# A change to a kernel

A Trainium2 kernel in raw Bass. Each change is traced through the code before it is run; then its result is given, and at the end why.

## The inputs

From the reference program:

~~~python
D_MODEL = 1024
BATCH = 1
SEQ = 256
DEPTH = 2
HEAD_DIM = 64
NA_HEADS = 8
DIFF_HEADS = 4
GQA_Q_HEADS = 8
GQA_KV_HEADS = 2
BRANCH_WIDTH = 512
N_BRANCHES = 3
D_FF = 2816
GRID_W = 64
NA_WIN_ROWS = 8
NA_WIN_COLS = 16
WINDOW = 128
BLOCK = 128
T5_BUCKETS = 32
T5_MAX_DIST = 128
T5_HEADS = DIFF_HEADS + GQA_Q_HEADS
NEG_INF = -1e30
EPS = 1e-6
PROJ_SPLITS = (
    NA_HEADS * HEAD_DIM, NA_HEADS * HEAD_DIM, NA_HEADS * HEAD_DIM,
    DIFF_HEADS * 2 * HEAD_DIM, DIFF_HEADS * 2 * HEAD_DIM, DIFF_HEADS * 2 * HEAD_DIM,
    GQA_Q_HEADS * HEAD_DIM, GQA_KV_HEADS * HEAD_DIM, GQA_KV_HEADS * HEAD_DIM,
)
W_IN_COLS = sum(PROJ_SPLITS)
PROJ_OFFSETS = tuple(sum(PROJ_SPLITS[:i + 1]) for i in range(len(PROJ_SPLITS) - 1))
CHUNK = 64
N_MEM = 256
N_A_LAYERS = DEPTH // 2
N_B_LAYERS = DEPTH - N_A_LAYERS
MAIN_WIDTH = 3 * D_MODEL // 4
MEM_WIDTH = D_MODEL // 4
MIX_WIDTH = MAIN_WIDTH + MEM_WIDTH
HG_HEAD_DIM = 128
HG_HEADS = MAIN_WIDTH // HG_HEAD_DIM
MEM_HEADS = 4
def setup_inputs(seed=0):
    out = dict(first_inputs(seed))
    for name, value in second_inputs(seed + 1).items():
        if name != "x":
            out[name + "_2"] = value
    return out
def setup_inputs(seed=0):
    import zlib
    import numpy as np
    out = dict(_drawn_inputs(seed))
    spreads = {}
    factors = {'b_gate': 8.0,
     'na_rpb': 3.627,
     'diff_subln_g': 3.693,
     'gqa_sink': 8.0,
     'ffn1_norm_2': 4.724,
     'mix_norm_2': 3.891,
     'mem_norm_2': 8.0,
     'mem_q_gain_2': 8.0,
     'mem_k_gain_2': 8.0,
     'hgrn_o_gain_2': 5.566,
     'fox_q_gain_2': 25.037,
     'kv_norm_2': 8.0,
     'fox_f_bias_2': 5.952,
     'fox_k_gain_2': 21.96,
     'ffn2_norm_2': 5.561}
    for name, (base, spread) in spreads.items():
        noise = np.random.default_rng([zlib.crc32(name.encode()), seed]).standard_normal(out[name].shape)
        drawn = base * np.exp(spread * noise) if base else spread * noise
        out[name] = __import__('jax').numpy.asarray(drawn.astype(out[name].dtype))
    for name, factor in factors.items():
        out[name] = (out[name] * factor).astype(out[name].dtype)
    return out
~~~

## The kernel

This version passes the check below. Parts that the changes do not touch are left out, as marked.

~~~python
import math
from contextlib import ExitStack
import numpy as np
import concourse.bass as bass
from concourse import mybir
F32 = mybir.dt.float32
F32R = mybir.dt.float32r
ALU = mybir.AluOpType
ACT = mybir.ActivationFunctionType
AX_X = mybir.AxisListType.X
P = 128
D_MODEL = 1024
# ... lines 13 to 17 left out
TT = SEQ // P
HD = 64
EPS = 1e-6
SCALE = HD ** -0.5
# ... lines 22 to 27 left out
C_ID, C_BLK, C_PRE, C_ONE, C_NAM, C_SEG, C_LEFT, C_HM, C_CAUS, C_HOT, C_GM, C_END = np.cumsum(
    [0, P, P, P, P, GRID_W, 7 * P, P, 7 * HD, TT * SEQ, 512, 512]).tolist()
R_NORM, R_FINAL, R_FFN1, R_MIX, R_MEM, R_KV, R_FFN2 = 0, 48, 56, 72, 88, 104, 112
R_BG, R_LB, R_HG, R_SUB, R_MQ, R_MK, R_FQ, R_FK, R_FB, R_BOTH, R_EPS = 0, 48, 54, 55, 57, 59, 61, 62, 63, 64, 72
def constants():
# ... lines 33 to 35 left out
    c[:, C_BLK:C_BLK + P] = r[:, None] // HD == r[None, :] // HD
    t0, t = r[:, None], r[None, :]
    for n in range(7):
# ... lines 39 to 42 left out
        if n < 6:
            m = (t0 // (2 * w) == t // (2 * w)) & ((t0 // w) % 2 == 0) & right
            c[:, C_HM + n * HD:C_HM + (n + 1) * HD] = np.where(t0 < HD, m[:, :HD], m[:, HD:])
    c[:, C_HM + 6 * HD:C_HM + 7 * HD] = np.tile(np.eye(HD), (2, 1))
# ... lines 47 to 91 left out
def mixed_transformer(nc, A, C, out):
# ... lines 93 to 113 left out
    MIX_UNITS = ([("na", j, j * P) for j in range(4)] + [("diff", 4 + j, (4 + j) * P) for j in range(4)]
                 + [("gqa", 8 + j, 8 * P + (j // 2) * HD) for j in range(4)])
# ... lines 116 to 132 left out
        before = [("sums", j - 1, 0)] if j else []
# ... lines 134 to 163 left out
    with ExitStack() as ctx:
# ... lines 165 to 189 left out
        lamp = sb("lamp", [P, DEPTH, 4, HD])
# ... lines 191 to 196 left out
        qn = nc.alloc_sbuf_tensor_at("qn", [P, 2, SEQ], F32, offset=qn_base)
        hll = nc.alloc_sbuf_tensor_at("hll", [P, 2, TT, P], F32R, offset=qn_base)
        relb = sb("relb", [32, 12])
        base = nc.sbuf_base
        sb("arena", [P, ARENA // 4])
        base = (base + 31) // 32 * 32
        def at(name, off, shape, dt=F32):
            n = 4
            for s in shape[1:]:
                n *= s
            assert off + n <= ARENA - 32, (name, off + n)
            return nc.alloc_sbuf_tensor_at(name, shape, dt, offset=base + off)
        K = 1024
        natl = at("natl", 0, [P, 2, TT, D_MODEL])
        hot = at("hot", 16 * K, [P, 1024])
        t5s = at("t5s", 20 * K, [P, 512])
        rpbp = at("rpbp", 22 * K, [P, DEPTH, P])
        hm = at("hm", 24 * K, [P, DEPTH, KT, 2 * SEQ], F32R)
        gmr = at("gmr", 56 * K, [16, P])
        gmem = at("gmem", 57 * K, [P, 16])
        qm = at("qm", 64 * K, [P, DEPTH, 2, SEQ])
        junk = at("junk", 68 * K, [P, D_MODEL])
        diag = at("diag", 72 * K, [P, 4, P])
        rstdm = at("rstdm", 74 * K, [P, SEQ])
        ssq = at("ssq", 81 * K, [P, 4])
        sqw = at("sqw", 56 * K, [P, 2, SEQ])
        rstdf = at("rstdf", 58 * K, [P, SEQ])
        onat = at("onat", 0, [P, TT, D_MODEL])
        act = at("act", 0, [P, FT, 2 * SEQ], F32R)
        qk = at("qk", 0, [P, 12, 2, SEQ])
        ymix = at("ymix", 0, [P, 12, 2 * SEQ], F32R)
        kdup = at("kdup", 24 * K, [P, 2, SEQ])
        vnat = at("vnat", 26 * K, [P, TT, 9 * P])
        gates = at("gates", 35 * K, [P, 24, SEQ])
        Lmix = at("Lmix", 59 * K, [P, 2, 2, TT, SEQ])
        PTmix = at("PTmix", 67 * K, [P, 2, 2, TT, SEQ])
        mrg = at("mrg", 59 * K, [P, KT, 2 * SEQ], F32R)
        biasr = at("biasr", 75 * K, [P, 4, 3 * P])
        hkq = at("hkq", 0, [P, 2, 6, SEQ])
        hk, hq = hkq[:, 0], hkq[:, 1]
        hg = at("hg", 12 * K, [P, 6, SEQ])
        hnat = at("hnat", 18 * K, [P, 2, TT, 2 * P])
        hlf = at("hlf", 22 * K, [P, 2, 2, SEQ])
        hqm = at("hqm", 26 * K, [P, 2, SEQ])
        hX = at("hX", 28 * K, [P, 2, 8, SEQ])
        hlh = at("hlh", 46 * K, [P, 2, 2, P], F32R)
# ... lines 243 to 250 stand in the diff
        yh = at("yh", 56 * K, [P, KT, 2 * SEQ], F32R)
        Lh = at("Lh", 72 * K, [P, 2, 2, TT, SEQ])
        PTh = at("PTh", 80 * K, [P, 2, 2, TT, SEQ])
        fq = at("fq", 0, [P, 6, SEQ])
        fg = at("fg", 6 * K, [P, 6, SEQ])
        fqm = at("fqm", 12 * K, [P, 2, SEQ])
        yf = at("yf", 14 * K, [P, KT, 2 * SEQ], F32R)
        Lf = at("Lf", 30 * K, [P, 2, 2, TT, SEQ])
        PTf = at("PTf", 38 * K, [P, 2, 2, TT, SEQ])
        fk = at("fk", 46 * K, [P, 6, SEQ])
        fv = at("fv", 52 * K, [P, TT, 6 * P])
        fb = at("fb", 58 * K, [P, TT, 12, SEQ])
        fz = at("fz", 84 * K, [P, 3, SEQ])
        fdn = at("fdn", 45 * K, [P, TT, 12])
        hkv = at("hkv", 58 * K, [P, KT, 2 * SEQ], F32R)
        caus = at("caus", 82 * K, [P, TT, SEQ])
        ps = ctx.enter_context(nc.psum_tensor("ps", [P, 8, 512], F32))
        ident, blk, pre, one = (cst[:, c:c + P] for c in (C_ID, C_BLK, C_PRE, C_ONE))
        gain = lambda tile, row: cols[:, tile, row:row + 1]
        raw_in = [sem(f"raw_in{i}") for i in range(RING)]
        hi_done, lo_done = sem("hi_done"), sem("lo_done")
        slot_done = sem("slot_done")
        acc_copied = sem("acc_copied")
        summed = sem("summed")
        acc_free = sem("acc_free")
        z_post = sem("z_post")
        gate_done = sem("gate_done")
        x_ready = sem("x_ready")
        sq_ready, sum_done, rstd_ready = sem("sq_ready"), sem("sum_done"), sem("rstd_ready")
        final_rstd = sem("final_rstd")
        h_hi, h_lo = sem("h_hi"), sem("h_lo")
        merged = sem("merged")
        silu_done, prod_ready = sem("silu_done"), sem("prod_ready")
        act_hi, act_lo = sem("act_hi"), sem("act_lo")
        down_done = sem("down_done")
        filled = [sem(f"filled{i}") for i in range(8)]
        drained = [sem(f"drained{i}") for i in range(8)]
        l_ready, p_exp, p_ready = sem("l_ready"), sem("p_exp"), sem("p_ready")
        y_hi, y_lo = sem("y_hi"), sem("y_lo")
        qn_sq, qn_rs, qn_done = sem("qn_sq"), sem("qn_rs"), sem("qn_done")
        f_gate, lf_done = sem("f_gate"), sem("lf_done")
        hx_ready, hs_ready = sem("hx_ready"), sem("hs_ready")
        ho_sq, ho_rs, ho_n = sem("ho_sq"), sem("ho_rs"), sem("ho_n")
        hl_hi, seg_ready = sem("hl_hi"), sem("seg_ready")
        hs_half, hn_rs, hn_mul, hg_mul = sem("hs_half"), sem("hn_rs"), sem("hn_mul"), sem("hg_mul")
        bias_in = [sem(f"bias_in{i}") for i in range(4)]
# ... lines 297 to 324 left out
        for c in (0, HD):
# ... lines 326 to 397 left out
        def _(pool):
# ... lines 399 to 409 left out
            pool.dma_start(lamp[:, :, :, :], bass.AP(lam.tensor, 0, [[0, P], [4 * HD, DEPTH], [HD, 4], [1, HD]])).then_inc(vec_in, 16)
# ... lines 411 to 423 left out
            for kind, *arg in PLAN:
                if kind == "mix":
                    l = arg[0]
                    for u, (what, j, _) in enumerate(MIX_UNITS):
                        for c in range(1 if what == "diff" else 2):
# ... lines 429 to 432 left out
                            if what == "na":
# ... lines 434 to 442 left out
                                tt(tile, tile, bass.AP(mask.tensor, mask.offset, [mask.ap[0], [0, 6], [1, GRID_W]]), ALU.add)\
# ... lines 444 to 464 left out
        def _(pe):
            n = Place()
            mm = nc.tensor.matmul
# ... lines 468 to 472 left out
            def statistics():
# ... lines 474 to 477 left out
                if what == "both":
                    mm(ps[:, 4, 0:SEQ], one, sqw[:, 0, :], start=True, stop=True)
                    mm(ps[:, 4, SEQ:], one, sq[:, 0, :], start=True, stop=True).then_inc(filled[4], 1)
                else:
                    last = mm(ps[:, 4, 0:SEQ], one, sq[:, 0, :], start=True, stop=True)
                    if what == "values":
                        for t in range(TT):
                            last = mm(ps[:, 4, SEQ + t:SEQ + t + 1], sq[:, 0, t * P:(t + 1) * P], one[:, 0:1], start=True, stop=True)
# ... lines 486 to 491 left out
            def upper(dst, r, col, rhs, first):
                mm(dst, whi[:, r, col:col + P], rhs, start=first, stop=False, skip_group_check=True)
            def lower(dst, r, col, rhs, last):
                return mm(dst[:, 0:SEQ], wlo[:, r, col:col + P], rhs[:, 0:SEQ], start=False, stop=last, skip_group_check=True)
            def product(dsts, r, cols_, rhs, first, last):
                for dst, col in zip(dsts, cols_):
                    upper(dst, r, col, rhs, first)
                for dst, col in zip(dsts, cols_):
                    ins = lower(dst, r, col, rhs, last)
                return ins
# ... lines 502 to 506 left out
            def narrow(ks, g, i, rhs, bank=None, ends=(0, KT - 1)):
                one_bank = bank is not None or i >= 2
                for k in ks:
                    for nt in range(2):
# ... lines 511 to 513 left out
                        mm(dst, whi[:, g % RING, w], rhs[:, k, 0:SEQ], start=first, stop=False, skip_group_check=True)
                        mm(dst, whi[:, g % RING, w], rhs[:, k, SEQ:], start=False, stop=False, skip_group_check=True)
                        last = mm(dst, wlo[:, g % RING, w], rhs[:, k, 0:SEQ], start=False, stop=k == ends[1], skip_group_check=True)
                return last
            def token_slot(g, e, bank, src, hooks=None, waits=None):
                weights(g)
                acc_bank(e)
                for k in range(KT):
# ... lines 522 to 524 left out
                    for t in range(TT):
                        dst = ps[:, bank, t * SEQ:(t + 1) * SEQ]
                        hi, lo = (src[:, k, b + t * P:b + (t + 1) * P] for b in (0, SEQ))
                        mm(dst, hi, w_hi, start=k == 0 and t == 0, stop=False, skip_group_check=True)
                        mm(dst, hi, w_lo, start=False, stop=False, skip_group_check=True)
                        last = mm(dst, lo, w_hi, start=False, stop=k == KT - 1, skip_group_check=True)
# ... lines 531 to 593 left out
            def qk_norm(src=qn, b=7):
# ... lines 595 to 597 left out
                mm(ps[:, b, :], blk, src[:, :, :].rearrange("p a n -> p (a n)"), start=True, stop=True).then_inc(filled[b], 1)
            def unit_steps(units, L, PT, queries, keys, values, ready, together=False):
                turned, value_fill = {}, {}
                u0 = n.u
                def mid(k):
                    if together:
                        weighted(k - 2)
                    if k < len(units):
                        ready(k)
                        for c, b in enumerate(unit_banks(units[k][0], k)[0]):
                            fill(b)
                            for a in range(TT):
                                rows_ = slice(HD * c, HD * c + HD)
                                last = mm(ps[:, b, a * SEQ:(a + 1) * SEQ],
                                          queries(k)[rows_, (1 - a) * P:(2 - a) * P], keys(k)[rows_, :],
                                          start=True, stop=True)
                            last.then_inc(filled[b], 1)
                def weighted(u):
                    if 0 <= u < len(units):
# ... lines 617 to 622 left out
                        for c in range(1 if kind == "diff" else 2):
                            m = P if kind == "diff" else HD
                            col = v + (0 if kind == "gqa" else m * c)
                            for t in range(TT):
                                last = mm(ps[m * c:m * c + m, bank, 0:SEQ], values(u)[:, t, col:col + m], PT[:, u % 2, c, t, :],
# ... lines 628 to 647 left out
            for kind, *arg in PLAN:
                if kind == "start":
# ... lines 650 to 679 left out
                    def token_factors():
# ... lines 681 to 684 left out
                        mm(ps[:, 3, :], one, diag[:, :, :].rearrange("p a n -> p (a n)"), start=True, stop=True).then_inc(filled[3], 1)
                    def later_vectors():
# ... lines 687 to 692 left out
                        mm(ps[0:12, 5, :], relb[:, :], hot[0:32, 0:512], start=True, stop=True).then_inc(filled[5], 1)
# ... lines 694 to 704 left out
                elif kind == "ffn":
                    duo(n.g, n.e, h, h_in, 6)
                    if n.f == 0:
                        pe.wait_ge(mk_sq, 1)
                        for l, b in enumerate((7, 5)):
                            fill(b)
                            mm(ps[:, b, :], blk, qm[:, l].rearrange("p a n -> p (a n)"), start=True, stop=True).then_inc(filled[b], 1)
# ... lines 712 to 800 left out
                elif kind == "branch":
                    for s in range(6):
# ... lines 803 to 806 left out
                        if s == 1:
                            for b in range(2):
                                fill(4 + b)
                                pe.wait_ge(ho_sq, n.o + 1)
                                mm(ps[:, 4 + b, :], one, Lmix[:, 0].rearrange("p c a n -> p (c a n)")[:, 512 * b:512 * b + 512],
# ... lines 812 to 816 left out
                        for nt in range(4):
                            dst = ps[:, 2 * ((n.e + s) % 2) + nt // 2, (nt % 2) * SEQ:(nt % 2 + 1) * SEQ]
                            for k in range(4):
                                w = slice(k * 512 + nt * P, k * 512 + (nt + 1) * P)
                                r = (n.g + s) % RING
                                mm(dst, whi[:, r, w], ymix[:, y0 + k, 0:SEQ], start=k == 0, stop=False)
                                mm(dst, whi[:, r, w], ymix[:, y0 + k, SEQ:], start=False, stop=False)
                                last = mm(dst, wlo[:, r, w], ymix[:, y0 + k, 0:SEQ], start=False, stop=k == 3)
# ... lines 825 to 882 left out
                elif kind == "hgrn":
                    e0 = n.e
                    turn_fill, cross_fill, sums_fill = {}, {}, {}
                    def head(what, hh, t):
                        if what == "turn":
                            pe.wait_ge(lf_done, hh // 2 + 1)
                            fill(2)
                            for t in range(TT):
                                last = nc.tensor.transpose(ps[:, 2, t * P:(t + 1) * P],
                                                           hlf[:, hh // 2 % 2, hh % 2, t * P:(t + 1) * P], ident)
                            last.then_inc(filled[2], 1)
                            turn_fill[hh] = n.fill[2]
                        elif what == "decay":
                            pe.wait_ge(drained[2], turn_fill[hh])
                            pe.wait_ge(seg_ready, 1)
                            def decays(dst, t_, rhs):
                                mm(dst, hlh[:, hh % 2, t_, :], rhs, start=True, stop=False)
                                return mm(dst, hll[:, hh % 2, t_, :], rhs, start=False, stop=True)
                            for t_ in range(TT):
                                fill(4 + t_)
                                if t == 0:
                                    last = decays(ps[:, 4 + t_, :], t_, hseg[:, 0:512])
                                else:
                                    decays(ps[:, 4 + t_, 0:3 * P], t_, hseg[:, 512:7 * P])
                                    last = decays(ps[:, 4 + t_, 3 * P:], t_, hseg[:, (7 + t_) * P:(8 + t_) * P])
                                last.then_inc(filled[4 + t_], 1)
                        elif what == "scores":
                            for t_ in t:
                                pe.wait_ge(hx_ready, 2 * hh + 2)
                                fill(6 + t_)
                                for lv in range(7):
                                    for b in (t_ * P, t_ * P + HD):
                                        k_ = q_ = hX[:, hh % 2, lv, b:b + HD]
                                        if lv == 6:
                                            k_, q_ = hk[:, hh, b:b + HD], hq[:, hh, b:b + HD]
                                        mm(ps[b - t_ * P:b - t_ * P + HD, 6 + t_, lv * HD:(lv + 1) * HD], k_, q_, start=True, stop=True)
                                b = t_ * P
                                mm(ps[0:HD, 6 + t_, 7 * HD:], hX[:, hh % 2, 6, b:b + HD], hX[:, hh % 2, 6, b + HD:b + P],
                                   start=True, stop=True).then_inc(filled[6 + t_], 1)
                        elif what == "cross":
                            pe.wait_ge(hx_ready, 2 * hh + 2)
                            fill(2)
                            mm(ps[:, 2, SEQ:SEQ + P], hX[:, hh % 2, 7, 0:P], hX[:, hh % 2, 7, P:], start=True, stop=True)\
                                .then_inc(filled[2], 1)
                            cross_fill[hh] = n.fill[2]
                        elif what == "sums":
                            pe.wait_ge(summed, e0 + 3 * (hh // 2) + 3)
                            pe.wait_ge(hs_ready, hh + 1)
                            pe.wait_ge(drained[2], cross_fill[hh])
                            b = sums_bank(hh)
                            fill(b)
                            sums_fill[hh] = b, n.fill[b]
                            rows_ = [hnat[:, hh // 2 % 2, t, hh % 2 * P:(hh % 2 + 1) * P] for t in range(TT)]
# ... lines 936 to 945 stand in the diff
                            b = norm_bank(hh)
                            b_, f_ = sums_fill[2 * hh + 1]
                            pe.wait_ge(drained[b_], f_)
                            fill(b)
                            mm(ps[:, b, :], one, root[:, :, :].rearrange("p a n -> p (a n)"), start=True, stop=True).then_inc(filled[b], 1)
                    q1 = n.q + 1
                    mid, end, mem_fill = unit_steps(MEM_UNITS, Lh, PTh, lambda k: hqm[:, k, :], lambda k: memk[:, 0, k, :],
                                          lambda k: memv[:, 0], lambda k: pe.wait_ge(qn_done, q1))
                    def turn_at(s, p):
                        for what, z in hgrn_order(s)[p]:
                            if what == "mid":
                                mid(z)
                            elif what == "end":
                                end(z)
                            else:
                                for w in head_work(z):
                                    if w != LAST_NORM:
                                        head(*w)
                    narrow_duo(n.g, h, h_in, 6)
                    for s in range(2, 13):
                        if s == 2:
                            qk_norm()
                        hooks = {2 * p + 1: (lambda p=p: turn_at(s, p)) for p in range(3)}
                        if s in (2, 5, 8):
                            token_slot(n.g + s, n.e + s, s % 2, h, hooks)
                        else:
                            narrow_slot(n.g + s, n.e + s, s, h, hooks)
                        turn_at(s, 3)
                    n.g += 13
                    n.e += 13
                    n.u += 2
                elif kind == "kv":
                    e0 = n.e
                    duo(n.g, n.e, hkv, h_in, 6)
                    for s in range(2, 7):
                        def between():
                            if s in (3, 5):
                                qk_norm(qn if s == 3 else sq[:, 6:8, :])
                        if 3 <= s < 6:
                            token_slot(n.g + s, n.e + s, 2 * ((n.e + s) % 2), hkv, {3: between})
                        else:
                            slot(n.g + s, n.g + s, n.e + s, n.e + s, hkv, nts=(1,) if s == 6 else (0, 1), hooks={3: between})
                    n.g += 7
                    n.e += 7
                elif kind == "fox":
                    q0 = n.q
                    turned_fill, av_fill = {}, {}
                    def scores(u):
# ... lines 994 to 998 left out
                        for c in range(2):
                            rows_ = slice(HD * c, HD * c + HD)
                            fill(4 + c)
                            mm(ps[:, 4 + c, 0:SEQ], queries[rows_, P:], keys[rows_, :], start=True, stop=True)
                            m = SEQ if what == "mem" else P
                            mm(ps[:, 4 + c, SEQ:SEQ + m], queries[rows_, 0:P], keys[rows_, 0:m], start=True, stop=True)\
# ... lines 1005 to 1016 left out
                    def values(u):
# ... lines 1018 to 1025 left out
                        for c in range(2):
                            o = ps[HD * c:HD * c + HD, 2, 0:SEQ]
                            col = slice(j * P + HD * c, j * P + HD * c + HD)
                            pt = PTf[:, u % 2, c].rearrange("p t q -> p (t q)")
                            mm(o, v_[:, 0, col], pt[:, 0:SEQ], start=True, stop=False, skip_group_check=True)
                            m = 0 if what == "mem" else P
                            last = mm(o[:, m:], v_[:, 1, col], pt[:, SEQ:2 * SEQ - m], start=False, stop=True, skip_group_check=True)
# ... lines 1033 to 1075 left out
        def _(act_e):
# ... lines 1077 to 1150 left out
            def qk_roots(dst=qn, b=7):
                n.use(b)
                flat = dst[:, :, :].rearrange("p a n -> p (a n)")
                rsqrt(flat, [(flat, ps[:, b, :])], HD, [b], qn_rs)
# ... lines 1155 to 1209 left out
            for kind, *arg in PLAN:
# ... lines 1211 to 1275 left out
                elif kind == "ffn":
# ... lines 1277 to 1303 left out
                    if n.f == 0:
                        load_roots()
                        for l, b in enumerate((7, 5)):
                            n.use(b)
                            act_e.wait_ge(filled[b], n.fill[b])
                            fn(qm[:, l].rearrange("p a n -> p (a n)"), ps[:, b, :], ACT.Ln, bias=epsc[:, 0:1], scale=1.0 / HD)\
# ... lines 1310 to 1317 left out
                    if arg[0] == 6:
# ... lines 1319 to 1326 left out
                        for d, b in roots:
                            act_e.wait_ge(filled[b], n.use(b))
                            fn(d[:, :, :].rearrange("p a n -> p (a n)"), ps[:, b, :], ACT.Ln, bias=epsc[:, 0:1],
                               scale=1.0 / HD).then_inc(drained[b], 1)
# ... lines 1331 to 1437 left out
                elif kind == "hgrn":
# ... lines 1439 to 1484 left out
                    for s in range(13):
# ... lines 1486 to 1515 left out
                        if s == 1:
# ... lines 1517 to 1519 left out
                            fn(qn[:, :, :].rearrange("p a n -> p (a n)"), ps[:, b, :], ACT.Ln, bias=epsc[:, 0:1],
                               scale=1.0 / HD).then_inc(drained[b], 1)
# ... lines 1522 to 1557 left out
                elif kind == "fox":
# ... lines 1559 to 1599 left out
                    for s in range(7):
# ... lines 1601 to 1608 left out
                        elif s == 2:
                            load_roots()
                            for d, b in ((qn, 3), (sq[:, 6:8, :], 7)):
                                act_e.wait_ge(filled[b], n.use(b))
                                fn(d[:, :, :].rearrange("p a n -> p (a n)"), ps[:, b, :], ACT.Ln, bias=epsc[:, 0:1],
                                   scale=1.0 / HD).then_inc(drained[b], 1)
# ... lines 1615 to 1647 left out
        def _(dve):
            n = Place()
            v = nc.vector
            def link(ins):
                n.link += 1
                ins.then_inc(dve_link, 1)
# ... lines 1654 to 1662 left out
            def add_up(dst, c, e, er, cr=None, scaled=True, root=None):
                dve.wait_ge(acc_copied, c + 1)
                v.tensor_tensor(dst, acc(er), accT[:, (c if cr is None else cr) % 2], ALU.add).then_inc(summed, 1)
# ... lines 1666 to 1684 left out
            def sum_squares(j, weighted=False):
                n.squares += 1
                dve.wait_ge(sq_ready, n.squares)
                if weighted:
                    for i in range(2):
                        k = 2 * j + i
                        if j == 0:
                            ins = v.tensor_scalar(sqw[:, i, :], sq[:, k, :], gain(1, R_BOTH + k), None, ALU.mult)
                        else:
                            ins = v.scalar_tensor_tensor(sqw[:, i, :], sq[:, k, :], gain(1, R_BOTH + k), sqw[:, i, :], ALU.mult, ALU.add)
                    link(ins)
                    if j == 3:
                        v.tensor_tensor(sqw[:, 0, :], sqw[:, 0, :], sqw[:, 1, :], ALU.add)
                if j:
                    link(v.tensor_tensor(sq[:, 0:2, :], sq[:, 0:2, :], sq[:, 2 * j:2 * j + 2, :], ALU.add))
                if j == 3:
                    v.tensor_tensor(sq[:, 0, :], sq[:, 0, :], sq[:, 1, :], ALU.add).then_inc(sum_done, 1)
# ... lines 1702 to 1709 left out
            def unit_steps(units, L, y, ytile, layer=0, together=False):
                turned, logits_fill = {}, {}
                def mid(k):
                    if together and 0 <= k - 2 < len(units):
                        n.use(unit_banks(units[k - 2][0], k - 2)[2])
                    if k < len(units):
                        kind, j, _ = units[k]
                        banks = unit_banks(kind, k)[0]
                        for c, b in enumerate(banks):
# ... lines 1719 to 1725 left out
                            if kind == "mem":
                                link(v.tensor_reduce(m, src, AX_X, ALU.max, negate=True))
# ... lines 1728 to 1740 left out
                            for a in range(TT):
                                ins = v.tensor_tensor_reduce(L[:, k % 2, c, a, :], src[:, a, :], toeplitz(r, a), -SCALE, 3e38,
                                                             ALU.add, ALU.min, m[:, a:a + 1])
                            ins.then_inc(drained[b], 1)
# ... lines 1745 to 1752 left out
                def end(k):
# ... lines 1754 to 1759 left out
                    if k < len(units):
# ... lines 1761 to 1768 left out
                        if kind == "gqa":
                            link(v.tensor_tensor(sm, sm, esnk[:, k % 2], ALU.add))
# ... lines 1771 to 1773 left out
                        for c in range(1 if kind == "diff" else 2):
                            for a in range(TT):
                                ins = v.tensor_scalar(L[:, k % 2, c, a, :], L[:, k % 2, c, a, :], r[:, c, a:a + 1], None, ALU.mult)
                        if kind == "diff":
                            link(ins)
                            for a in range(TT):
                                ins = v.scalar_tensor_tensor(L[:, k % 2, 0, a, :], L[:, k % 2, 1, a, :], r[:, 1, a:a + 1],
                                                             L[:, k % 2, 0, a, :], ALU.mult, ALU.add)
                        ins.then_inc(p_ready, 1)
# ... lines 1783 to 1793 left out
            def small_vectors():
                lam4 = lamp[:, :, :, :].rearrange("p l (a b) n -> p l a b n", b=2)
                for l in range(DEPTH):
                    link(v.tensor_tensor(lam4[:, l, :, 0, :], lam4[:, l, :, 0, :], lam4[:, l, :, 1, :], ALU.mult))
                    link(v.tensor_reduce(lamw[:, l, 0:2], lam4[:, l, :, 0, :], AX_X, ALU.add))
# ... lines 1799 to 1807 left out
                link(v.tensor_scalar(both, both, EPS, None, ALU.add))
# ... lines 1809 to 1819 left out
                link(v.tensor_scalar(lbc[:, 3, :], lbc[:, 2, :], -1.0, 1.0, ALU.mult, ALU.add))
                for l in range(DEPTH):
                    lam_init = 0.8 - 0.6 * math.exp(-0.3 * l)
                    link(v.tensor_tensor(lamw[:, l, 4:5], lamw[:, l, 3:4], lamw[:, l, 2:3], ALU.subtract))
                    link(v.tensor_scalar(lamw[:, l, 4:5], lamw[:, l, 4:5], -lam_init, None, ALU.add))
            for kind, *arg in PLAN:
                if kind == "start":
# ... lines 1827 to 1848 left out
                    v.tensor_tensor(memk[:, 0], acc(0), accT[:, 0], ALU.add).then_inc(summed, 1)
# ... lines 1850 to 1881 left out
                    v.scalar_tensor_tensor(t5s[0:12, :], ps[0:12, 5, :], 1.0 / SCALE, hot[0:12, 512:1024],
                                           ALU.mult, ALU.add).then_inc(t5_done, 1)
# ... lines 1884 to 1900 left out
                elif kind == "ffn":
# ... lines 1902 to 1924 left out
                    if arg[0] == 6:
                        dve.wait_ge(fz_log, 3)
                        v.tensor_tensor_scan(fz[:, 0, :], fz[:, 2, :], fz[:, 1, :], 0.0, ALU.add, ALU.subtract).then_inc(fl_ready, 1)
# ... lines 1928 to 1931 left out
                    def gate_rows(heads):
                        for hh in heads:
                            ins = v.scalar_tensor_tensor(fb[:, 0, hh, :], fb[:, 1, hh, :], fdn[:, 1, hh:hh + 1], caus[:, 0, :],
                                                         ALU.subtract, ALU.add)
                        link(ins)
                        for hh in heads:
                            v.scalar_tensor_tensor(fb[:, 1, hh, 0:P], fb[:, 1, hh, 0:P], fdn[:, 0, hh:hh + 1], caus[:, 1, 0:P],
                                                   ALU.subtract, ALU.add)
# ... lines 1940 to 1943 left out
                    for s in range(FT // 2):
# ... lines 1945 to 1963 left out
                        if arg[0] == 4 and 1 <= s <= 4:
                            dve.wait_ge(final_rstd, 1)
                            for k in (2 * s - 2, 2 * s - 1):
                                ins = v.scalar_tensor_tensor(xT[:, k, :], xT[:, k, :], gain(0, R_FINAL + k), rstdf[:, :],
                                                             ALU.mult, ALU.mult)
                            ins.then_inc(x_ready, 1)
                            n.x += 1
                        if s in (5, 10):
                            dve.wait_ge(x_ready, n.x + 2 * (s // 5) - 2)
                            pair = (s // 5 * 2 - 2, s // 5 * 2 - 1)
                            for j in pair:
# ... lines 1975 to 1981 left out
                                link(v.scalar_tensor_tensor(t, ps[:, b:b + 2, SEQ:], 0.5, x2, ALU.mult, ALU.add))
                                v.scalar_tensor_tensor(x2, ps[:, b:b + 2, 0:SEQ], 0.5, t, ALU.mult, ALU.add).then_inc(x_ready, 1)
# ... lines 1984 to 1991 left out
                elif kind == "mix":
                    l = arg[0]
                    mid, end = unit_steps(MIX_UNITS, Lmix, ymix, lambda k: k, l, together=True)
                    for s in range(27):
# ... lines 1996 to 2010 left out
                        elif s == 14:
                            dve.wait_ge(acc_copied, c + 1)
                            b = 2 * (e % 2)
                            for g_ in range(2):
                                src = slice(HD * g_, HD * g_ + HD)
                                for half in range(2):
                                    v.tensor_tensor(kdup[HD * half:HD * half + HD, g_, :], ps[src, b, 0:SEQ],
                                                    accT[src, c % 2, 0, :], ALU.add)
                            v.tensor_tensor(sq[:, 0, :], ps[:, b + 1, 0:SEQ], accT[:, c % 2, 1, :], ALU.add).then_inc(summed, 1)
# ... lines 2020 to 2031 left out
                elif kind == "branch":
                    Lw = Lmix[:, 0].rearrange("p c a n -> p (c a n)")
                    d4 = sq[:, 4:8, :].rearrange("p a n -> p (a n)")
                    for s in range(6):
# ... lines 2036 to 2053 left out
                        v.scalar_tensor_tensor(gt, gt, 1.0, ps[:, b:b + 2, :].rearrange("p b (a n) -> p (b a) n", a=2),
                                               ALU.add, ALU.mult).then_inc(summed, 1)
                        dve.wait_ge(acc_free, n.e + s)
                        v.memset(ssum[:, 0, 0, :], 0.0).then_inc(acc_free, 1)
                        if s >= 2:
                            dve.wait_ge(summed, n.e + s + 1)
                            g0_ = gates[:, j:j + 4, :]
                            if i == 2:
                                link(v.tensor_tensor(g0_, g0_, gt, ALU.add))
                            else:
                                for m in (0, 2):
                                    v.tensor_tensor(gt[:, m:m + 2], g0_[:, m:m + 2], gt[:, m:m + 2], ALU.add).then_inc(merged, 1)
# ... lines 2066 to 2073 left out
                elif kind == "out":
# ... lines 2075 to 2083 left out
                    def residual(s):
# ... lines 2085 to 2089 left out
                        link(v.tensor_tensor(t, ps[:, b:b + 2, SEQ:], x2, ALU.add))
                        v.tensor_tensor(x2, ps[:, b:b + 2, 0:SEQ], t, ALU.add).then_inc(x_ready, 1)
# ... lines 2092 to 2102 left out
                    for s in range(4):
                        e = n.e + s
                        x2 = xT[:, 2 * s:2 * s + 2, :]
                        if arg[0] == 3:
                            dve.wait_ge(slot_done, n.g + s + 1)
                            src = ps[:, FOX_OUT_BANKS[s], :].rearrange("p (a n) -> p a n", a=2)
                            v.tensor_tensor(x2, x2, src, ALU.add).then_inc(x_ready, 1)
                            if s:
                                dve.wait_ge(summed, e)
                            v.memset(ssum[:, 0, 0, :], 0.0).then_inc(summed, 1)
                        elif s >= 2:
                            residual(s)
                        if s == 2:
                            split(n.g + 5, n.g + 5)
                        norm_pair(s, arg[1])
                        sum_squares(s)
                        if s == 1:
                            split(n.g + 4, n.g + 4)
                    if arg[0] == 3:
                        dve.wait_ge(summed, n.e + 4)
                        v.memset(ssum[:, 0, 0, :], 0.0).then_inc(acc_free, 11)
                    n.g += 4
                    n.e += 4
                    n.x += 4
                elif kind == "hgrn":
                    def head(what, hh, t):
                        if what == "turn":
                            n.use(2)
                            dve.wait_ge(hl_hi, hh + 1)
                            hi = hlh[:, hh % 2].rearrange("p a n -> p (a n)")
                            v.tensor_tensor(hll[:, hh % 2].rearrange("p a n -> p (a n)"), ps[:, 2, 0:SEQ], hi.bitcast(F32), ALU.subtract)\
                                .then_inc(drained[2], 1)
                        elif what == "decay":
                            for b in (4, 5):
                                n.use(b)
                                dve.wait_ge(drained[b], n.fill[b])
                            if t == 0:
                                dve.wait_ge(z_post, n.post0 + 2 * (hh // 2) + 2)
                            flat = hk[:, hh, :]
                            for lv in range(4 * t, 4 * t + 4):
                                w = 1 << lv
                                d = hX[:, hh % 2, lv, :].rearrange("p (b s j) -> p b s j", s=2, j=w)
                                kq = bass.AP(flat.tensor, flat.offset, [flat.ap[0], [2 * w, P // w], [6 * SEQ + w, 2], [1, w]])
                                ins = v.tensor_tensor(d, d, kq, ALU.mult)
                            ins.then_inc(hx_ready, 1)
                        elif what == "scores":
                            a, m, top = t[0], len(t), 6 + t[-1]
# ... lines 2150 to 2156 stand in the diff
                            ins = v.tensor_reduce(hdiag[:, a:a + m, :], hmul[:, a:a + m, :].rearrange("p t (l n) -> p t n l", l=7), AX_X, ALU.add)
                            if m == TT:
                                ins.then_inc(drained[top], 1)
                                dve.wait_ge(drained[top], n.fill[top])
                            else:
# ... lines 2162 to 2168 stand in the diff
                            n.use(2)
                            dve.wait_ge(filled[2], n.fill[2])
                            v.tensor_copy(hcross[:, :], ps[:, 2, SEQ:SEQ + P]).then_inc(drained[2], 1)
                        elif what == "sums":
                            n.use(sums_bank(hh))
                        else:
                            n.use(norm_bank(hh))
                    def normed(p):
                        dve.wait_ge(hn_rs, p + 1)
                        root = hroot if p == 1 else sq[:, 6:8, :]
                        pair = sq[:, 2 * p:2 * p + 2, :]
                        v.scalar_tensor_tensor(pair, pair, gain(1, R_HG), root[:, :, :], ALU.mult, ALU.mult).then_inc(hn_mul, 1)
                    mid, end = unit_steps(MEM_UNITS, Lh, yh, lambda k: 6 + k)
                    def turn_at(s, p):
                        for what, z in hgrn_order(s)[p]:
                            if what == "mid":
                                mid(z)
                            elif what == "end":
                                end(z)
                            else:
                                for w in head_work(z):
                                    head(*w)
                    def y_gates(p):
                        dve.wait_ge(z_post, n.post0 + 7 + p)
                        gate = hg[:, 2 * p:2 * p + 2, :]
                        link(v.scalar_tensor_tensor(gate, gate, 1.0, accT[:, p % 2], ALU.add, ALU.mult))
                    def y_gated(p):
                        pair = sq[:, 2 * p:2 * p + 2, :]
                        dve.wait_ge(hn_mul, p + 1)
                        v.tensor_tensor(pair, pair, hg[:, 2 * p:2 * p + 2, :], ALU.mult).then_inc(hg_mul, 1)
                    def y_lower(p):
                        n.y_hi += 1
                        dve.wait_ge(y_hi, n.y_hi)
                        yb = yh[:, 2 * p:2 * p + 2, :]
                        v.tensor_tensor(yb[:, :, SEQ:], sq[:, 2 * p:2 * p + 2, :], yb[:, :, 0:SEQ].bitcast(F32), ALU.subtract)\
                            .then_inc(y_lo, 1)
                    n.post0, n.half = n.post, 0
                    def split_at(s, p):
                        if p == (3 if s < 6 or s == 12 else 0 if s % 3 == 0 else 2) and s > 1:
# ... lines 2208 to 2213 stand in the diff
                                split_at(s, p)
                            turn_at(s, p)
                            if (s, p) == (11, 0):
                                y_gates(0)
                                y_gated(0)
                            if (s, p) == (12, 1):
                                y_lower(0)
                                y_gates(1)
                                y_gated(1)
                        hp, part = ((s - 1) // 3, (s - 1) % 3) if s < 10 else (s - 10, 3)
                        t = accT[:, 1 if part == 2 else s % 2 if part == 3 else 0]
                        dst = hqm[:, :, :] if s == 0 else t
                        src = ps[:, 2 * s:2 * s + 2, 0:SEQ] if s < 2 else ps[:, s % 2, :].rearrange("p (a n) -> p a n", a=2)
                        dve.wait_ge(slot_done, n.g + s + 1)
                        dve.wait_ge(rstd_ready, n.n)
                        if s and part != 1 and n.post > n.post0:
                            dve.wait_ge(z_post, n.post)
                        if s and part == 1:
                            for a in range(TT):
                                last = v.tensor_scalar(hnat[:, hp % 2, a, :], ps[:, s % 2, a * SEQ:(a + 1) * SEQ],
                                                       rstd[:, SEQ + a:SEQ + a + 1], None, ALU.mult)
                            last.then_inc(summed, 1)
                        elif part >= 2 and s:
                            v.scalar_tensor_tensor(dst, src, 0.5, rstd2, ALU.mult, ALU.mult).then_inc(summed, 1)
                        else:
                            v.tensor_tensor(dst, src, rstd2, ALU.mult).then_inc(summed, 1)
                        if s and part != 1:
                            n.post += 1
                        if s == 2 or s >= 6:
                            split_at(s, 3)
                        if part == 2 and s:
                            dve.wait_ge(z_post, n.post)
                            q_ = hq[:, 2 * hp:2 * hp + 2, :]
                            link(v.scalar_tensor_tensor(q_, q_, 1.0, t, ALU.add, ALU.mult))
                        turn_at(s, 3)
                        if s == 1:
                            split(n.g + 3, n.g + 3)
                        if s and part == 0:
                            dve.wait_ge(z_post, n.post)
                            for i in range(2):
                                hh = 2 * hp + i
                                link(v.tensor_scalar(t[:, i, :], t[:, i, :], lbc[:, 3, hh:hh + 1], lbc[:, 2, hh:hh + 1],
                                                     ALU.mult, ALU.add))
                            v.tensor_scalar(hk[:, 2 * hp:2 * hp + 2, :], t, -1.0, 1.0, ALU.mult, ALU.add)
                            v.tensor_scalar(hlf[:, hp % 2], t, 1e-18, None, ALU.max).then_inc(f_gate, 1)
                        if s == 1:
                            qk_norm(hqm[:, :, :], gain(1, R_MQ))
# ... lines 2261 to 2275 left out
                elif kind == "kv":
                    for s in range(7):
# ... lines 2278 to 2285 left out
                        else:
                            dve.wait_ge(acc_copied, c + 1)
                            v.tensor_tensor(fz[:, 0, :], ps[:, 2 * (e % 2) + 1, 0:SEQ], accT[:, c % 2, 1, :], ALU.add).then_inc(summed, 1)
# ... lines 2289 to 2291 left out
                            v.tensor_scalar(fz[:, 0, :], fz[:, 0, :], gain(1, R_FB), None, ALU.add).then_inc(fz_ready, 1)
# ... lines 2293 to 2299 left out
                elif kind == "fox":
                    p0 = n.post
                    turned_fill = {}
                    def logits(u):
# ... lines 2304 to 2306 left out
                        for c in range(2):
# ... lines 2308 to 2313 left out
                            if what == "mem":
                                m = negm[:, u % 2, c, :]
                                link(v.tensor_reduce(m, ps[:, b, :].rearrange("p (a n) -> p a n", a=TT), AX_X, ALU.max, negate=True))
                                v.tensor_scalar(m, m, SCALE, None, ALU.mult).then_inc(l_ready, 1)
                                continue
                            for a in range(TT):
                                m = P if a else SEQ
                                ins = v.tensor_tensor_reduce(Lf[:, u % 2, c, a, 0:m], ps[:, b, a * SEQ:a * SEQ + m],
                                                             fb[:, a, 2 * j + c, 0:m], -SCALE, 3e38, ALU.add, ALU.min,
                                                             negm[:, u % 2, c, a:a + 1])
                            ins.then_inc(drained[b], 1)
                    def scaled(u):
# ... lines 2326 to 2335 left out
                        for c in range(2):
                            for a in range(TT):
                                m = P if a and FOX_UNITS[u][0] == "fox" else SEQ
                                pt = Lf[:, u % 2, c, a, 0:m]
                                ins = v.tensor_scalar(pt, pt, r[:, c, a:a + 1], None, ALU.mult)
                        ins.then_inc(p_ready, 1)
# ... lines 2342 to 2361 left out
                    def gates_of(p):
                        dve.wait_ge(z_post, p0 + p + 1)
                        v.tensor_scalar(fg[:, 2 * p:2 * p + 2, :], accT[:, p % 2], 0.5, 0.5, ALU.mult, ALU.add).then_inc(gate_done, 1)
# ... lines 2365 to 2424 left out
~~~

## The check

Each version is built for the chip and then run in the instruction-level simulator with its race detector on. The run must end, and the outputs must be finite and agree with the reference within bounds. A version can fail by a data race, a semaphore race, a deadlock, NaN or inf, wrong values, a read of memory that it has not written, or a refusal by the build. The simulator fills memory that was never written with NaN and refuses most reads of bytes that still belong to an earlier tile. The race detector takes semaphore waits and drains, with what follows from them, as order. Queue order serves between TensorE's matmuls and transposes, except in the row-tile case below; on another engine it does not order a compute instruction's write after an earlier compute instruction's read, whatever the distance. It also counts as data races, when nothing orders them, two engines on one PSUM bank and 32-partition quadrant, reads included; two matmuls from different row tiles of one tiling mode into one bank and quadrant; and two Pool instructions in which different Q7 cores both read or both write the same 16 partitions, the cores being counted from each operand's start partition. A wait on an engine's compute instruction covers its earlier compute instructions. Most reads of SBUF or PSUM bytes last written under another tensor's name are refused, padding included.

## Change 1, to the kernel above

~~~diff
--- before.py
+++ after.py
@@ -243,8 +243,8 @@
         hcst = at("hcst", 72 * K, [P, 8 * P + 7 * HD])
         hseg = at("hseg", 48 * K, [P, 9 * P], F32R)
         hmask = at("hmask", 52 * K + 512, [P, 7 * HD])
-        hdiag = at("hdiag", 54 * K + 256, [P, 2, HD])
-        hrect = at("hrect", 54 * K + 768, [P, 2, HD])
+        hS = at("hS", 54 * K + 256, [P, TT, P])
+        hdiag = at("hdiag", 75 * K + 512, [P, TT, HD])
         hcross = at("hcross", 55 * K + 256, [P, P])
         hroot = at("hroot", 64 * K, [P, 2, SEQ])
         hmul = at("hmul", 72 * K, [P, TT, 7 * HD])
@@ -936,10 +936,7 @@
                             outs = [ps[:, b, (t + 1) * P:(t + 2) * P] for t in range(TT)]
                             mm(outs[1], rows_[0], hcross[:, :], start=True, stop=False, skip_group_check=True)
                             for t in range(TT):
-                                mm(outs[t][:, HD:], rows_[t], hrect[:, t, :], start=False, stop=True, skip_group_check=True)
-                            for t in range(TT):
-                                last = mm(outs[t][:, 0:HD], rows_[t][0:HD], hdiag[0:HD, t, :], start=False, stop=True,
-                                          skip_group_check=True)
+                                last = mm(outs[t], rows_[t], hS[:, t, :], start=False, stop=True, skip_group_check=True)
                             last.then_inc(filled[b], 1)
                         else:
                             root = hroot if hh == 1 else sq[:, 6:8, :]
@@ -2150,7 +2147,7 @@
                             for t_ in t:
                                 n.use(6 + t_)
                                 dve.wait_ge(filled[6 + t_], n.fill[6 + t_])
-                            v.tensor_copy(hrect[0:HD, a:a + m, :], ps[0:HD, 6 + a:6 + a + m, 7 * HD:])
+                            v.tensor_copy(hS[0:HD, a:a + m, HD:], ps[0:HD, 6 + a:6 + a + m, 7 * HD:])
                             mask = bass.AP(hmask[:, :].tensor, hmask[:, :].offset, [hmask[:, :].ap[0], [0, m], [1, 7 * HD]])
                             v.tensor_tensor(hmul[:, a:a + m, :], ps[:, 6 + a:6 + a + m, 0:7 * HD], mask, ALU.mult).then_inc(drained[6 + a], 1)
                             dve.wait_ge(drained[6 + a], n.fill[6 + a])
@@ -2162,7 +2159,8 @@
                                 n.half += 1
                                 ins.then_inc(hs_half, 1)
                                 dve.wait_ge(hs_half, n.half)
-                            last = v.tensor_copy(hrect[HD:, a:a + m, :], hdiag[HD:, a:a + m, :])
+                            v.tensor_copy(hS[HD:, a:a + m, HD:], hdiag[HD:, a:a + m, :])
+                            last = v.tensor_copy(hS[0:HD, a:a + m, 0:HD], hdiag[0:HD, a:a + m, :])
                             if top == 7:
                                 last.then_inc(hs_ready, 1)
                         elif what == "cross":
@@ -2208,6 +2206,7 @@
                             split(n.g + s + 2, n.g + s + 2)
                     for s in range(13):
                         if s == 0:
+                            v.memset(hS[HD:, :, 0:HD], 0.0)
                             split(n.g + 2, n.g + 2)
                         for p in range(3):
                             if s > 2:
~~~

### Trace

1. The hunks, in order.
   - Allocation: `hrect` goes. `hS` [P, 2, 128] F32 is placed at 54K+256, and `hdiag` [P, 2, 64] moves to 75K+512.
   - PE `sums`: two matmuls over `hrect` and two K=64 matmuls over `hdiag` become two K=128 matmuls over `hS`.
   - DVE `scores`, first copy: PSUM banks 6/7, columns 448:512, rows 0:64, now go to `hS[0:HD, a:a+m, HD:]`.
   - DVE `scores`, end: one copy becomes two, into `hS[HD:, .., HD:]` and `hS[0:HD, .., 0:HD]`. The last one carries `hs_ready`.
   - DVE at s == 0: memset of `hS[HD:, :, 0:HD]`.

2. Bytes of `hS`. 2*128*4 = 1024, so it covers 54K+256 to 55K+256. `hmask` is 448*4 = 1792 bytes from 52K+512 and ends at 54K+256. `hcross` starts at 55K+256. The new tensor fills exactly the old `hdiag` + `hrect` span and touches both neighbours without overlap.

3. Bytes of `hdiag`. `hmul` is 2*448*4 = 3584 bytes from 72K and ends at 75K+512. `hdiag` takes 512 bytes and ends at 76K. The start is a multiple of 32, and the end is well inside an arena that already holds `PTh` up to 88K. Two other tensors cover this spot: `hcst` (72K to 77K+768) and `Lh` (72K to 80K), whose slot 0 is 72K to 76K. `yh` is 16K from 56K and ends at 72K.

4. Does `hdiag` destroy part of `hcst` before it is read? Its bytes are columns 7P to 8P of `hcst`. PE's decay step has `pe.wait_ge(seg_ready, 1)` before it reads `hseg`. The `scores` matmuls follow `pe.wait_ge(hx_ready, 2 * hh + 2)`, and DVE writes `hmul` and `hdiag` only after `dve.wait_ge(filled[6 + t_], ...)`. The conversion code is left out, but `hmul` already overwrites columns 0 to 7P at that same point, a few instructions earlier. If `seg_ready` stands for the finished `hseg`, which PE needs whole, the left block has been read too.

5. Does `hdiag` collide with the memory units in `Lh[:, 0]`? Its bytes are `Lh[:, 0, 1, 1, 128:]`.
   - `hdiag` lives only inside one `scores` call: the reduce writes it, and the two copies read it before the call ends. PE no longer reads it.
   - A later ScalarE write of that slot for a memory unit needs DVE's `l_ready`. That increment is on a later DVE instruction, so it covers the `hdiag` reads.
   - An earlier memory unit's PE reads must finish before `hmul` covers 72K to 75K+512, and DVE gets there through `filled[6 + t_]`, a PE increment that covers earlier PE instructions.
   - One asymmetry remains. A call with t = (0,) writes `hmul[:, 0]` at 72K to 73K+768, all in c = 0, while `hdiag[:, 0]` lies in c = 1. It would matter only if such a call fell between the two c's of one unit. The order function is left out, but it places `mid` and `end` as whole steps (`mid(z)`, `end(z)`), and the heads' work stands between steps.

6. Is every quarter of `hS` written before PE reads `hS[:, t, :]`? Rows 0:64, columns 64:128 come from the PSUM copy. Rows 64:128, columns 64:128 and rows 0:64, columns 0:64 come from the two new copies. Rows 64:128, columns 0:64 come from the memset. For t = (0, 1), a = 0 and m = 2 fill both t. For split calls, (0,) fills t 0 and (1,) fills t 1, and only `top == 7` increments. `pe.wait_ge(hs_ready, hh + 1)` thus covers all the copies, and the memset too, as earlier DVE instructions. No NaN quarter is left.

7. Does anything overwrite the zeros later, or still use the bytes at s == 0? The tensors over 54K+256 to 55K+256 are `hm` (24K to 56K), `gates` (35K to 59K) and `fv` (52K to 58K). `hX` ends at 44K, `act` ends at 44K and `hseg` at 52K+512. `hm` serves the start and `gates` the mix branches. Their sums pass through `merged`, the out products, and then DVE's own waits on later slots, before the hgrn loop. `fv` belongs to the attention that follows. Heads write only the other three quarters, so the zeros hold for all six heads.

8. The arithmetic. Formerly columns 64:128 received rows × `hrect`, whose top was the rectangle and whose bottom was the `hdiag` bottom. Columns 0:64 received `rows_[t][0:HD]` × the `hdiag` top. Now the same blocks sit in one 128×128 operand, with zeros at lower left. `hnat` is finite, so the added products are 0.

9. PSUM flags. `outs[1]` is columns 256:384 and starts with `start=True`, which clears the whole bank's bits. `outs[0]`, columns 128:256, is then written with `start=False` for the first time: the bits are clear, so it overwrites. Formerly this happened in two halves of 64 columns. `outs[1]` has its bits set and adds to the cross term, as it should. The Trainium skill's PSUM page states this overwrite-where-clear rule per column. All matmuls have full K and full M, hence one row tile, and the flag `skip_group_check=True` is kept.

10. Same-engine order on DVE. Reduce to copies: for m == 2, `drained[top]` is incremented by the reduce and waited for. For m == 1, `hs_half` is incremented and waited for. Both copies stand behind that wait, the added one included. They write disjoint quarters, so nothing is needed between them.

11. Next head. Does DVE's first write to `hS` run over PE's reads for the previous head? The first write is the PSUM copy, in the same place and behind the same `filled[6 + t_]` wait as the old `hrect` write, and PE already read all of `hrect` in `sums`. The new last `hS` matmul belongs to the same `sums` step, which that PE increment covers if `sums` precedes it in PE order; the old `hrect` reads required exactly this. The next reduce overwrites `hdiag` after this head's copies read it. The old lower-half copy read `hdiag` at this same point, under the same `hs_ready` chain, and the added copy is now the instruction that carries the increment. The `hmul` write and wait also stand between.

12. Operands. The copies run partition 0 to 0 and 64 to 64 with one input each. The memset starts at partition 64 in SBUF. The PSUM read keeps its shape [64, m, 64], which matches the destination slice. The matmul has moving [128, 128] and stationary [128, 128], both F32. No DVE instruction gains a second SBUF input in another quadrant.

13. Weighing. No wait was removed, `hs_ready` still rises once per head, and all four quarters of `hS` have a writer. The riskiest new access is `hdiag` inside `Lh` slot 0 and `hcst`. It is closed by `dve.wait_ge(filled[6 + t_], n.fill[6 + t_])` in front and, if a memory unit follows, by DVE's later `l_ready` behind, with the unprinted head order as the remaining doubt. The forecast is that the version passes.

Verdict before the run: it passes the check (chance of passing: 86 in 100).

### Result

The version passed the check. It also gave the right result on a Trainium2 chip.

## Why change 1 passed

A near version failed with a data race:

~~~text
RaceCondition: Single-core race (core 0)
WRITE(hS_88) without proper synchronization with prior op READ(hS_88) which is DVE instruction #1418, but this WRITE is only synchronized with DVE instructions through #1417.
Prior Instruction I-17242 : DVE TensorCopy wait:S[drained7]>=28 out=[dt.float32@hS_88_set+16448:[[256, 64], [128, 2], [1, 64]]] in=[dt.float32@hS_88_set+16384:[[256, 64], [128, 2], [1, 64]]] 
Current Instruction I-17243 : DVE Memset out=[dt.float32@hS_88_set+16384:[[256, 64], [128, 2], [1, 64]]] mode=Const constant=0  update:S[hs_ready]++1
~~~

From that version to this one:

~~~diff
--- before.py
+++ after.py
@@ -245,4 +245,5 @@
         hmask = at("hmask", 52 * K + 512, [P, 7 * HD])
         hS = at("hS", 54 * K + 256, [P, TT, P])
+        hdiag = at("hdiag", 75 * K + 512, [P, TT, HD])
         hcross = at("hcross", 55 * K + 256, [P, P])
         hroot = at("hroot", 64 * K, [P, 2, SEQ])
@@ -2151,5 +2152,5 @@
                             v.tensor_tensor(hmul[:, a:a + m, :], ps[:, 6 + a:6 + a + m, 0:7 * HD], mask, ALU.mult).then_inc(drained[6 + a], 1)
                             dve.wait_ge(drained[6 + a], n.fill[6 + a])
-                            ins = v.tensor_reduce(hS[:, a:a + m, 0:HD], hmul[:, a:a + m, :].rearrange("p t (l n) -> p t n l", l=7), AX_X, ALU.add)
+                            ins = v.tensor_reduce(hdiag[:, a:a + m, :], hmul[:, a:a + m, :].rearrange("p t (l n) -> p t n l", l=7), AX_X, ALU.add)
                             if m == TT:
                                 ins.then_inc(drained[top], 1)
@@ -2159,6 +2160,6 @@
                                 ins.then_inc(hs_half, 1)
                                 dve.wait_ge(hs_half, n.half)
-                            v.tensor_copy(hS[HD:, a:a + m, HD:], hS[HD:, a:a + m, 0:HD])
-                            last = v.memset(hS[HD:, a:a + m, 0:HD], 0.0)
+                            v.tensor_copy(hS[HD:, a:a + m, HD:], hdiag[HD:, a:a + m, :])
+                            last = v.tensor_copy(hS[0:HD, a:a + m, 0:HD], hdiag[0:HD, a:a + m, :])
                             if top == 7:
                                 last.then_inc(hs_ready, 1)
@@ -2206,4 +2207,5 @@
                     for s in range(13):
                         if s == 0:
+                            v.memset(hS[HD:, :, 0:HD], 0.0)
                             split(n.g + 2, n.g + 2)
                         for p in range(3):
~~~

The bottom rows of `hS` need their diagonal block in columns 64:128 and zeros in columns 0:64. The near version reduced straight into `hS[:, a:a + m, 0:HD]`, copied rows 64:128 to the right, then cleared the source with `v.memset(hS[HD:, a:a + m, 0:HD], 0.0)`.

The message names that pair. TensorCopy I-17242 reads from +16384 (row 64, column 0, at 256 elements a row), and Memset I-17243 writes the same pattern. The Memset is ordered only through DVE #1417, not #1418, the copy. The deciding rule is the check's: on DVE, queue order does not order a write after an earlier read.

Here the reduce goes to the separate `hdiag`. Both copies read it and write disjoint quarters of `hS`. The zeros are written once, at `if s == 0:`, and no printed line reads or rewrites them on DVE. PE gets them with the copies through `pe.wait_ge(hs_ready, hh + 1)`.

The next overwrite of `hdiag` is ordered too: `dve.wait_ge(drained[6 + a], n.fill[6 + a])` waits for the `hmul` multiply, which follows the previous copies, before the next reduce. The kernel before the change copied `hdiag` into `hrect` and cleared nothing.

The trace in hindsight. The forecast was right. Steps 6, 10 and 11 decide it: every quarter has a writer, the two copies write disjoint quarters, and the `hmul` write and wait stand before `hdiag` is written again. Step 3 is false where it says that two other tensors cover the new place of `hdiag`: `biasr` (75K to 81K) and `fb` (58K to 82K) cover it as well. Neither is named in the printed hgrn code, and `Lh` slot 0 already covered these bytes, so the forecast does not change. The other recounts agree: `hS` 1024 bytes, `hmul` ending at 75K+512, `hdiag` on columns 896:1024 of `hcst` and in slot 0, c = 1 of `Lh`.

Steps 4, 5 and 7 rest partly on left-out lines: the `hseg` conversion, the head order, and the waits after the earlier users of 54K+256 to 55K+256. Step 11 conditions the reuse of `hS` on PE order. The simulator pass settles these doubts for its checker, and the chip run shows the right result there.

To carry over. When a Vector-engine block is moved within one buffer and its old place then cleared, check for a wait between the copy's read and the clear. A separate source with zeros written once in advance needs no such wait, but its own next overwrite must still be ordered after the copies.
